# A change to a kernel

A Trainium2 kernel in Tile. Each change is traced through the code before it is run; then its result is given, and at the end why.

## The inputs

From the reference program:

~~~python
D_MODEL = 1024
BATCH = 1
SEQ = 256
DEPTH = 1
GRID_W = 64
CTX_LEN = 256
HEAD_DIM = 64
ROPE_THETA = 10000.0
NORM_EPS = 1e-6
F32 = jnp.float32
A_HEADS = 4
A_QK = HEAD_DIM
A_V = 2 * HEAD_DIM
A_QBLOCK = 128
B_HEADS = 4
B_DK = HEAD_DIM // 2
B_DV = HEAD_DIM
B_GATE_RANK = 16
B_GATE_TAU = 16.0
B_CHUNK = 64
C_HEADS = 4
C_DH = HEAD_DIM
NA_ROWS = 8
NA_COLS = 16
A_WIDTH = A_HEADS * A_V
B_WIDTH = B_HEADS * B_DV
C_WIDTH = C_HEADS * C_DH
MIX_WIDTH = A_WIDTH + B_WIDTH + C_WIDTH
IN_SIZES = (A_HEADS * 2 * A_QK, A_HEADS * 2 * A_QK, A_WIDTH,
            B_HEADS * B_DK, B_HEADS * B_DK, B_WIDTH, B_WIDTH, 2 * B_GATE_RANK,
            C_WIDTH, C_WIDTH, C_WIDTH)
IN_WIDTH = sum(IN_SIZES)
N_GROUPS = 4
EXPERTS_PER_GROUP = 8
N_EXPERTS = N_GROUPS * EXPERTS_PER_GROUP
TOP_K = 2
EXPERT_HIDDEN = 512
MOE_BLOCK = 128
DEPTH_2 = 2
CHUNK = 64
Q_BLOCK = 128
EPS = 1e-6
A_HEADS_2 = 8
A_NOPE = 64
A_ROPE = 32
A_VDIM = 64
A_QLORA = 256
A_KVLORA = 128
B_DIM = 64
POOL_CH = 64
def setup_inputs(seed=0):
    out = dict(first_inputs(seed))
    for name, value in second_inputs(seed + 1).items():
        if name != "x":
            out[name + "_2"] = value
    return out
def setup_inputs(seed=0):
    import zlib
    import numpy as np
    out = dict(_drawn_inputs(seed))
    spreads = {}
    factors = {'diff_sub_g': 3.909,
     'gla_b_decay': 3.305,
     'gla_norm_g': 5.83,
     'na_rel_bias': 50.343,
     'b_router_group': 7.248,
     'b_router_expert': 3.128,
     'q_norm_g_2': 3.09,
     'kv_norm_g_2': 3.105,
     'b_group_2': 8.0,
     'b_expert_2': 2.843,
     'final_g_2': 21.352,
     'pool_scale_2': 3.116}
    for name, (base, spread) in spreads.items():
        noise = np.random.default_rng([zlib.crc32(name.encode()), seed]).standard_normal(out[name].shape)
        drawn = base * np.exp(spread * noise) if base else spread * noise
        out[name] = jnp.asarray(drawn.astype(out[name].dtype))
    for name, factor in factors.items():
        out[name] = (out[name] * factor).astype(out[name].dtype)
    return out
~~~

## The kernel

This version passes the check below. Parts that the changes do not touch are left out, as marked.

~~~python
import math
from contextlib import ExitStack
import numpy as np
import concourse.bass as bass
import concourse.tile as tile
from concourse import mybir
from concourse._compat import with_exitstack
F32 = mybir.dt.float32
F32R = mybir.dt.float32r
I32 = mybir.dt.int32
AF = mybir.ActivationFunctionType
OP = mybir.AluOpType
# ... lines 13 to 31 left out
    def __init__(self, kind, first, n, at=0, spare=False):
        self.kind, self.first, self.n, self.at, self.spare = kind, first, n, at, spare
        self.width = 128 // n
def _plan(start, statics, wide, early, wides, pairs, late):
# ... lines 36 to 39 left out
    blocks = [Block("static", start + wide * i, wide) for i in range(lead)] + quads[:early]
    for r, halves in enumerate(wides):
        blocks += [Block("rank", r, 1, 128 * i) for i in range(halves)]
    blocks += [Block("rank", len(wides) + 2 * i, 2) for i in range(pairs)] + quads[early:]
    main = len(blocks)
    blocks += [Block("rank", len(cap) + 2 * i, 2, spare=True) for i in range(SPARE // 2)]
    return start, statics, lead, blocks, main, len(cap), cap
PLAN = {1: _plan(8, 4, 2, 3, (2, 1), 2, 2), 2: _plan(8, 8, 4, 0, (), 4, 4)}
def _layout_columns():
    sizes = [("qa", 512), ("ka", 512), ("va", 512), ("qb", 128), ("kb", 128), ("vb", 256), ("rb", 256),
             ("gb", 32), ("qn", 256), ("kn", 256), ("vn", 256)]
    cols, o = {}, 0
    for n, s in sizes:
        cols[n] = np.arange(o, o + s)
        o += s
    return cols
WIN_BLOCKS = ["kbqb", "vb", "rb", "ka0", "qa0", "ka1", "qa1", "va0", "va1", "kn", "qn", "vn"]
def _consts_main():
    i_ = np.arange(128)
    ident = np.eye(128)
# ... lines 60 to 77 left out
    return np.concatenate([ident, strict, iota1, rev8, pad], 1).astype(np.float32)
CM = {"ident": (0, 128), "strict": (128, 256), "iota1": (256, 512), "rev8": (512, 520), "key1": (520, 521),
# ... lines 80 to 82 left out
N_CM = 712
# ... lines 84 to 94 left out
    same = (u // 64) == (s // 64)
# ... lines 96 to 123 left out
    st = np.concatenate([s0, s1], 1)
# ... lines 125 to 135 left out
C2 = {"cos": (0, 256), "sin": (256, 512), "mla": (512, 896), "st": (896, 1280), "neg": (1280, 1664),
      "tri": (1664, 1792), "band": (1792, 1792 + 4 * 384)}
VEC = {}
def _vec_slots():
# ... lines 140 to 146 stand in the diff
N_VEC = _vec_slots()
def layout(inputs):
    g = {k: np.asarray(v) for k, v in inputs.items()}
    a = {}
# ... lines 151 to 155 left out
    bg = np.zeros((128, 2, 512), np.float32)
    bm = g["b_mod"][0].reshape(3, 4, 512)[1:]
    for i in range(4):
        bg[32 * i:32 * i + 2] = bm[None, :, i]
    a["bg"] = bg.reshape(128, 1024)
    cols = _layout_columns()
    order = {"kbqb": np.concatenate([cols["kb"], cols["qb"]]), "vb": cols["vb"], "rb": cols["rb"],
             "kn": cols["kn"], "qn": cols["qn"], "vn": cols["vn"]}
    for n in ("ka", "qa", "va"):
        order[n + "0"], order[n + "1"] = cols[n][:256], cols[n][256:]
    w = g["w_in"][0]
    a["win"] = np.stack([w[:, order[n]].reshape(8, 128, 256).transpose(1, 0, 2) for n in WIN_BLOCKS])
    wg = np.zeros((1024, 64), np.float32)
    wg[:, 0:16] = w[:, cols["gb"][:16]]
    wg[:, 32:48] = w[:, cols["gb"][16:]]
# ... lines 171 to 190 left out
    for l in range(2):
        w = g["w_in_2"][l]
        kr = np.tile(np.arange(384, 416), 4)
        blocks = [np.arange(0, 256), np.concatenate([np.arange(256, 384), kr])]
        blocks += [np.arange(416 + 256 * i, 416 + 256 * (i + 1)) for i in range(4)]
        win2.append(np.stack([w[:, b].reshape(8, 128, 256).transpose(1, 0, 2) for b in blocks]))
# ... lines 197 to 209 left out
    a["win2"], a["wuq2"], a["wsm2"] = np.stack(win2), np.stack(wuq2), np.stack(wsm2)
    a["wout2"] = g["w_out_2"].reshape(2, 2, 4, 128, 2, 512).transpose(0, 4, 1, 3, 2, 5).reshape(2, 4, 128, 4, 512)
    v = np.zeros((128, N_VEC), np.float32)
    def put(name, arr):
        o0, o1 = VEC[name]
        v[:arr.shape[0], o0:o1] = arr
    def col(vec):
        return vec.reshape(-1, 128).T
# ... lines 218 to 223 stand in the diff
    put("ggla", np.tile(g["gla_norm_g"][0], 2)[:, None])
    one = np.zeros((128, 1), np.float32)
    one[16] = one[48] = 1.0
    put("one", one)
    a["br"] = np.stack(br).reshape(1, 108)
    for l in range(2):
        put(f"n1g{l}", col(g["norm1_g_2"][l]))
        put(f"n2g{l}", col(g["norm2_g_2"][l]))
        put(f"qg{l}", col(g["q_norm_g_2"][l]))
        put(f"kvg{l}", col(g["kv_norm_g_2"][l]))
# ... lines 234 to 240 stand in the diff
    dc = np.clip(c[None, :] - c[:, None], -15, 15) + 15
    st = np.clip(c - 8, 0, 48)
    ok = (c[None, :] >= st[:, None]) & (c[None, :] < st[:, None] + 16)
    idx = np.where(ok, dr * 31 + dc, 15 * 31)
    rp = np.concatenate([g["na_rel_bias"][0].reshape(4, 15 * 31), np.full((4, 1), NEG, np.float32)], 1)
    a["bias"] = rp[:, idx].reshape(4, 2, 128, 256).transpose(2, 0, 1, 3)
    a["cm"], a["c1"], a["c2"] = _consts_main(), _consts_first(), _consts_second()
# ... lines 248 to 250 left out
class Stream:
    def __init__(self, nc, pool, slots, queue=None):
        self.nc, self.pool, self.free = nc, pool, list(slots)
        self.queue = queue or nc.sync
        self.specs, self.ready = [], []
        self.want, self.held = 0, []
        self.kinds = {}
    def unit(self, slot, dt=F32):
        u = Unit()
        u.slot = slot
        if self.kinds.get(slot, (None,))[0] != dt:
# ... lines 262 to 264 left out
    def add(self, src, dst=None):
        self.specs.append((src, dst))
    def pump(self):
        while self.specs:
            src, dst = self.specs[0]
            if dst is not None:
                self.queue.dma_start(dst, src)
                self.specs.pop(0)
                continue
            if not self.free:
                return
            if callable(src):
# ... lines 277 to 288 stand in the diff
    def reserve(self, n):
        self.want += n
    def borrow(self, dt=F32):
        return self.unit(self.held.pop(0), dt)
    def release(self, *units):
        for u in units:
            if self.want:
                self.want -= 1
                self.held.append(u.slot)
            else:
                self.free.append(u.slot)
        self.pump()
class K:
    pass
def _flat1(ap):
    n = len(ap.shape)
    ap = ap.rearrange("e p a b -> (e p) a b") if n == 4 else ap.rearrange("e p a -> (e p) a")
    return _flat(ap)
def _flat(ap):
    n = len(ap.shape)
# ... lines 309 to 313 left out
def hybrid_kernel(ctx: ExitStack, tc: tile.TileContext, A, out, dbg=None):
    nc = tc.nc
    pe, act, dve, pool = nc.tensor, nc.scalar, nc.vector, nc.gpsimd
    cons = ctx.enter_context(tc.tile_pool(name="cons", bufs=1))
    ringp = ctx.enter_context(tc.tile_pool(name="ringp", bufs=1))
    ctx.enter_context(tc.manual_schedule())
    def dump(name, ap):
        if dbg is not None and name in dbg:
            nc.gpsimd.dma_start(dbg[name], ap)
    def mark(label):
        if dbg is not None and "_mark" in dbg:
            dbg["_mark"](label)
    S = Stream(nc, ringp, range(RING - LENT - 1))
    lent = [S.unit(RING - LENT + i, F32R if i < 8 else F32) for i in range(LENT)]
    X = Unit()
    def take_x(u):
        X.u, X.t = u, u.t.rearrange("p (a d) -> p a d", a=2)
    take_x(S.unit(RING - LENT - 1))
    vecs = cons.tile([128, N_VEC], F32, name="vecs")
    cm = cons.tile([128, N_CM], F32, name="cm")
    S.add(A["vecs"], vecs)
    S.add(A["x"].rearrange("(a p) d -> p a d", p=128), X.t)
    S.add(A["cm"], cm)
    S.add(A["ctx"])
    S.add(_flat(A["wmod0"][0]))
    def stream_first(wgb, small):
        S.add(_flat(A["win"][0]))
        S.add(_flat(A["wgb"]), wgb)
        for u in range(1, 8):
            S.add(_flat(A["wmod0"][u]))
        for src, dst in small:
            S.add(src, dst)
        S.add(A["c1"])
        for b in range(1, 12):
            S.add(_flat(A["win"][b]))
            if 2 <= b < 10:
                S.add(A["wmod"][0, b - 2])
            if b == 9:
                S.add(A["bg"])
        S.add(_flat(A["bias"]))
        for u in range(8):
            S.add(A["wmod"][1, u])
        for u in range(4):
            S.add(_flat(A["wout"][u]))
    routes = {}
    def expert(R, u):
# ... lines 360 to 366 stand in the diff
        def get():
            if key not in routes:
                return None
            R = routes[key]
            ap = _flat1(src[bass.ds(expert(R, rank), 1)][(slice(None),) + sub])
            if rank < 2:
                return ap
            if "n" not in R.regs:
                nr = PLAN[key[0]][5]
                R.regs["n"] = nc.values_load(R.info[0:1, nr + SPARE + 1:nr + SPARE + 2], engines=[ENG.SP], min_val=0,
                                             max_val=32)
            return ap, R.regs["n"] > rank
        return get
    def add_moe(key, ups, dns, nu, nd):
        _, _, lead, blocks, NL, _, _ = PLAN[key[0]]
# ... lines 382 to 387 stand in the diff
        for p in range(NL + 1):
            if p < NL:
                add(p, ups, nu)
            if p > 0 and p != lead:
                add(p - 1, dns, nd)
            if p == lead - 1:
# ... lines 394 to 400 stand in the diff
                if b == 0:
                    S.add(A["c2"][:, 0:1792])
                if b == 1:
                    S.add(_flat(A["wuq2"][l]))
                    S.add(A["wsm2"][l])
            S.add(A["c2"][:, 1792:])
# ... lines 407 to 413 stand in the diff
        return cm[:, CM[n][0]:CM[n][1]]
    ident = cmc("ident")
    ones = cons.tile([128, 128], F32, name="ones")
    dve.memset(ones, 1.0)
# ... lines 418 to 432 left out
    def inv_root(wk, v, n, tag, tiles=None):
# ... lines 434 to 451 left out
    def transpose_cols(ps, src, dst, scale, bias, off):
        for dp in range(4):
            pt = bank(ps)
            for i in range(2):
                for a in range(2):
                    pe.transpose(pt[:, i * 256 + a * 128:i * 256 + (a + 1) * 128],
                                 src[:, a, (2 * dp + i) * 128:(2 * dp + i + 1) * 128], ident)
            for i in range(2):
# ... lines 460 to 462 left out
                if i == 0:
                    if bias is None:
                        act.activation(o, s, AF.Copy, scale=scale[:, dt:dt + 1])
                    else:
                        act.activation(o, s, AF.Identity, scale=scale[:, dt:dt + 1], bias=bias[:, dt:dt + 1])
                elif bias is None:
                    dve.tensor_scalar(o, s, scale[:, dt:dt + 1], None, op0=OP.mult)
                else:
                    dve.tensor_scalar(o, s, scale[:, dt:dt + 1], bias[:, dt:dt + 1], op0=OP.mult, op1=OP.add)
    TERMS = ((0, 0), (0, 1), (1, 0))
    def mm3(out, w, h, first, last, flip=False):
        for i, (pw, ph) in enumerate(TERMS):
# ... lines 475 to 477 left out
            pe.matmul(out, lhsT=a, rhs=b, start=first and i == 0, stop=last and i == 2, skip_group_check=True)
    def blk(t, a, hf):
        return t[:, a, hf * 512:(hf + 1) * 512]
    def inv_rms(wk, ss, n, shape, tag):
        r = wk.tile(shape, F32, name="rs" + tag)
        act.activation(r, ss, AF.Ln, scale=1.0 / n, bias=epst)
        act.activation(r, r, AF.Exp, scale=-0.5)
        return r
    BUFS = {"ps": 4, "tr": 2, "po": 2}
    def bank(ps, tag="ps"):
        return ps[tag].tile([128, 512], F32, name=tag, tag=tag, bufs=BUFS[tag])
    def banks(name):
# ... lines 490 to 493 left out
        E.ps = {"tr": low, "po": low, "ps": E.scores.enter_context(tc.tile_pool(name="psS" + name, bufs=1, space=PSUM))}
        return E
    def out_begin(ps, mixT, order):
        O = K()
        O.mixT, O.order, O.n = mixT, order, 0
        O.us = [S.take() for _ in range(4)]
        O.w = [u.t.rearrange("p (f c) -> p f c", f=4) for u in O.us]
        O.po = bank(ps, "tr")
# ... lines 502 to 507 left out
    def out_part(O, n):
        out_mm(O, O.po, 0, slice(0, 512), range(O.n, n))
# ... lines 510 to 529 left out
        R.mm = lambda: tag("mm", bufs=4 - R.nh)
# ... lines 531 to 668 left out
    def first_phase():
        with ExitStack() as es:
            wk = es.enter_context(tc.tile_pool(name="wkA", bufs=1))
# ... lines 672 to 679 left out
            lam = spareq[:, 256:384].rearrange("p (a b) -> p a b", a=2)
# ... lines 681 to 694 left out
            blocks = []
# ... lines 696 to 725 left out
            xn = b1.t.rearrange("p (a d) -> p a d", a=2)
# ... lines 727 to 765 left out
            def h_piece(dt):
                hf = wh.tile([128, 512], F32, name="hf", bufs=2)
                for i in range(2):
                    sl = slice(i * 256, (i + 1) * 256)
                    act.activation(hf[:, sl], xrs[dt // 4][:, dt % 4, sl], AF.Identity, scale=G1[:, dt, i:i + 1],
                                   bias=modT[:, 0, dt, i:i + 1])
# ... lines 772 to 1032 left out
            def g_step(i):
                for d in range(2):
# ... lines 1035 to 1041 left out
                    if i < 3:
                        last = 64 * j + (63 if d == 0 else 0)
# ... lines 1044 to 1080 left out
            bias = Unit()
# ... lines 1082 to 1226 left out
            last = proj_t(vnt, 0)
# ... lines 1228 to 1257 left out
    def moe_phase(kind, l, R, final=None):
        _, _, lead, blocks, NL, NR, _ = PLAN[kind]
        NS = NR + SPARE
        hid = 512 if kind == 1 else 256
        nf = hid // 128
        uw = 2 * hid
        nh = uw // 512
        key = (kind, l)
        with ExitStack() as es:
            wx = es.enter_context(tc.tile_pool(name=f"wkX{kind}{l}", bufs=1))
            wk = es.enter_context(tc.tile_pool(name=f"wkM{kind}{l}", bufs=1))
            es.callback(R.es.close)
            mm, y = R.mm, R.y
            mark("route")
            scale = G2 if kind == 1 else vec(f"n2g{l}")
            bias = None
            if kind == 1:
                bias = wx.tile([128, 8], F32, name="bias2")
# ... lines 1276 to 1286 left out
            def sel_p(g):
                P = wk.tile([128, 2, 256], F32R, name="P")
                i = 2 * g
                while i < min(2 * g + 2, len(blocks)):
                    blk, m = blocks[i], 1
# ... lines 1292 to 1373 left out
            def place_units():
# ... lines 1375 to 1377 left out
                for a in range(2):
                    pe.transpose(pu[0:32, 128 + a * 128:256 + a * 128], rpm[:, a], ident)
# ... lines 1380 to 1384 left out
                act.activation(R.rT, pu[0:32, 128:384], AF.Copy)
# ... lines 1386 to 1393 left out
            def gates():
                dg = wx.tile(s4, F32, name="dg")
                dve.tensor_sub(dg, lg, gm.to_broadcast(s4))
# ... lines 1397 to 1401 left out
                dve.reduce_sum(pg.rearrange("p a x o -> p a (x o)"), dg.rearrange("p a g o -> p a (g o)"), axis=AX.X)
                w1 = wx.tile(s4, F32, name="w1")
                dve.tensor_scalar(w1, e2, 1.0, None, op0=OP.add)
                dve.tensor_mul(w1, w1, pg.to_broadcast(s4))
# ... lines 1406 to 1408 left out
                dve.tensor_mul(o1, o1, w1.to_broadcast(s8))
                dve.tensor_mul(o2, o2, e2.to_broadcast(s8))
# ... lines 1411 to 1415 left out
                dve.tensor_copy(R.Gf[:, :, :, 0], cmc("tok").rearrange("p (a o) -> p a o", o=1).to_broadcast([128, 2, 32]))
            def publish():
                pq = mm()
# ... lines 1419 to 1421 left out
                routes[key] = R
                S.pump()
            def tables():
                pq = mm()
                for a in range(2):
# ... lines 1427 to 1430 left out
                    pe.transpose(pq[0:32, 256 + a * 128:384 + a * 128], R.Gd[:, a], ident)
# ... lines 1432 to 1434 left out
                act.activation(R.gT, pq[0:32, 256:512], AF.Copy)
            def unit_gates():
                pw = mm()
# ... lines 1438 to 1442 left out
                dve.tensor_copy(R.G[:, :, :, 0], cmc("tok").rearrange("p (a o) -> p a o", o=1).to_broadcast([128, 2, NS]))
            st = {}
            per = 2 if kind == 1 else 4
            def shared(p):
                return p < len(blocks) and blocks[p].at > 0
            class Ring:
# ... lines 1449 to 1451 left out
                def units(self, p, tag, n):
                    if shared(p):
                        return self.kept.pop(tag)
                    if (p, tag) == (lead - 1, "down") and self.S is S:
                        return self.kept.pop("ahead")
                    us = [self.S.take() for _ in range(n)]
                    if (p, tag) == (lead - 2, "down") and self.S is S:
                        self.kept["ahead"] = [self.S.take() for _ in range(n)]
# ... lines 1460 to 1462 left out
                def done(self, p, us):
                    if not shared(p + 1):
                        self.S.release(*us)
                def up(self, p, dt, hf):
                    if dt % per == 0 and hf == 0:
                        self.us = self.units(p, ("up", dt), blocks[p].n)
# ... lines 1469 to 1471 left out
                    if dt % per == per - 1:
                        self.done(p, self.us)
                def down(self, p, f, hf):
# ... lines 1475 to 1480 stand in the diff
                    self.done(p, self.ds)
            def reload(p, slots):
                sub = Stream(nc, ringp, slots, pool)
                sub.kinds = S.kinds
                first = blocks[p].first
                es = [nc.values_load(R.info[0:1, u:u + 1], engines=[ENG.Pool], min_val=0, max_val=31)
                      for u in (first, first + 1)]
                ups, dns = (A["up1"], A["dn1"]) if kind == 1 else (A["gu2"][l], A["dn2"][l])
                for src, n in ((ups, 8 // per), (dns, nf // 2)):
                    for i in range(n):
                        for e in es:
                            sub.add(_flat1(src[bass.ds(e, 1)][:, i]))
                sub.pump()
                return Ring(sub)
            def pair_mm(out, x_of, ws, start, stop):
                w = 128 // len(ws)
                for e, wt in enumerate(ws):
                    pe.matmul(out[w * e:w * e + w], lhsT=x_of(w * e, w * e + w), rhs=wt, start=start, stop=stop)
            def up(p, src, hooks=()):
# ... lines 1500 to 1503 left out
                for h in hooks.get(-1, ()):
                    h()
                for dt in range(8):
                    for hf in range(nh):
                        pair_mm(pu[:, hf * 512:(hf + 1) * 512], lambda a, b: xg[:, dt, c + a:c + b], src.up(p, dt, hf),
                                dt == 0, dt == 7)
                    src.up_done(p, dt)
                    for h in hooks.get(dt, ()):
# ... lines 1512 to 1517 left out
            def tr(p):
                s = st[p]
                pt = mm()
                for f in range(nf):
                    pe.transpose(pt[:, f * 128:(f + 1) * 128], s.hd[:, f * 128:(f + 1) * 128], ident)
                s.hT = wk.tile([128, nf, 128], F32, name="hdT")
                act.activation(s.hT.rearrange("p f s -> p (f s)"), pt[:, 0:hid], AF.Copy)
                gt = grp[p // 2][1]
                s.gt, s.sm = gt[:, p % 2, 1:2], wk.tile([128, 256], F32R, name="sm", bufs=2)
                dve.tensor_scalar(s.sm, iota, gt[:, p % 2, 0:1], None, op0=OP.is_equal)
            def split_y(p, hf, pd):
                s = st[p]
                end = p == NL - 1 and hf == 1
                yh = wk.tile([128, 512], F32R, name="P" if end else "yh")
                yl = wk.tile([128, 512], F32R, name="xg" if end else "yl")
                if kind == 1:
                    dve.scalar_tensor_tensor(pd, pd, s.gt, gmod[:, hf * 512:(hf + 1) * 512], op0=OP.mult, op1=OP.mult)
                    act.activation(yh, pd, AF.Copy)
                    dve.tensor_sub(yl, pd, yh.bitcast(F32))
                else:
# ... lines 1538 to 1559 stand in the diff
                    for i in range(2):
                        pe.matmul(y[2 * a + hf], lhsT=s.sm[:, a * 128:(a + 1) * 128], rhs=s.y[hf][i], start=False,
                                  stop=True, skip_group_check=True)
            def spare(p, nun):
                if p == len(blocks):
                    return
                with tc.If(nun > 2 * (p - NL)):
# ... lines 1567 to 1570 left out
                    hT = area[:, 1024:1024 + hid].rearrange("p (f s) -> p f s", f=nf)
# ... lines 1572 to 1576 left out
                    pg = mm()
                    c0 = 128 * b
                    for e in range(2):
                        for a in range(2):
                            c = c0 + 64 * e
                            pe.matmul(pg[64 * e:64 * e + 64, 0:2], lhsT=P.bitcast(F32)[:, a, c:c + 64],
                                      rhs=R.G[:, a, blocks[p].first + e], start=(a == 0), stop=(a == 1))
# ... lines 1584 to 1588 left out
                    for dt in range(8):
                        for hf in range(nh):
                            pair_mm(pu[:, hf * 512:(hf + 1) * 512], lambda u, v: xg[:, dt, c0 + u:c0 + v],
# ... lines 1592 to 1595 left out
                    pt = mm()
                    for f in range(nf):
                        pe.transpose(pt[:, f * 128:(f + 1) * 128], hd[:, f * 128:(f + 1) * 128], ident)
                    act.activation(hT.rearrange("p f s -> p (f s)"), pt[:, 0:hid], AF.Copy)
                    for hf in range(2):
                        pd = mm()
                        for f in range(nf):
                            pair_mm(pd, lambda u, v: hT[:, f, u:v], src.down(p, f, hf), f == 0, f == nf - 1)
                        if kind == 1:
                            dve.scalar_tensor_tensor(yt, pd, gt[:, 1:2], gmod[:, hf * 512:(hf + 1) * 512],
                                                     op0=OP.mult, op1=OP.mult)
                        else:
                            dve.tensor_scalar(yt, pd, gt[:, 1:2], None, op0=OP.mult)
                        for a in range(2):
                            pe.matmul(y[2 * a + hf], lhsT=smw[:, a * 128:(a + 1) * 128], rhs=yt, start=False,
                                      stop=True, skip_group_check=True)
# ... lines 1612 to 1617 stand in the diff
                               3: [gates, first[3]], 5: [tables], 7: [unit_gates]}
            else:
                first_hooks = {-1: [first[0], rank_experts, first[1]], 1: [place_units], 3: [publish, first[2]],
                               4: [gates, first[3]], 6: [tables], 7: [unit_gates]}
            ring_src = Ring(S)
            ng = (NL + 1) // 2
            ALL = [(0, 0), (1, 0), (0, 1), (1, 1)]
            for p in range(NL + 1):
                g = p // 2
                if p == NL - 2:
# ... lines 1628 to 1637 stand in the diff
                if p == 0:
                    up(p, ring_src, first_hooks)
                    sel_p(1)
                    sel_g(0)
                else:
                    up(p, ring_src)
                for z in range(2):
# ... lines 1645 to 1647 left out
                    if p >= 2 and z == 0:
                        scat(p - 2, ALL[2:])
                if p % 2 == 1 and g + 1 < ng:
                    sel_g(g + 1)
# ... lines 1652 to 1665 stand in the diff
            junk = {}
            def square(a, i, hf, on_act):
                x, o = y[2 * a + hf] if i == 0 else blk(X.t, a, hf), ss[:, a, i, hf:hf + 1]
                if on_act not in junk:
                    junk[on_act] = mm()
                if on_act:
                    act.activation(junk[on_act], x, AF.Square, scale=1.0 / 32, accum_out=o)
# ... lines 1673 to 1678 stand in the diff
                    dve.tensor_mul(blk(X.t, a, hf), y[2 * a + hf], fgu.t[:, hf * 512:(hf + 1) * 512])
            square(0, 0, 0, True)
            keep(1, 0)
            square(1, 0, 0, True)
# ... lines 1683 to 1691 left out
                square(1, 1, 1, False)
            dve.scalar_tensor_tensor(v[:, :, 0:1], ss[:, :, 0, 0:1], EPS, ss[:, :, 0, 1:2], op0=OP.add, op1=OP.add)
            if nv == 2:
                dve.tensor_add(v[:, :, 1:2], ss[:, :, 1, 0:1], ss[:, :, 1, 1:2])
# ... lines 1696 to 1703 stand in the diff
            if final == 1:
                xn = R.lu.t.rearrange("p (a d) -> p a d", a=2)
                for a, hf in ((0, 0), (0, 1), (1, 0), (1, 1)):
# ... lines 1707 to 1714 stand in the diff
        with ExitStack() as es:
            wk = es.enter_context(tc.tile_pool(name=f"wkB{l}", bufs=1))
            E = banks(f"B{l}")
            ps = E.ps
# ... lines 1719 to 1723 left out
            hl = S.borrow(F32R)
            sets = [[S.borrow(F32R) for _ in range(2)] for _ in range(2)]
            hT = [u.t.rearrange("p (k t) -> p k t", k=8) for u in (hu, hl)]
            ready = []
            def prep():
# ... lines 1729 to 1732 left out
                u = S.take()
                hi, lo = (v.t for v in sets[n % 2])
                halves = [slice(q * 1024, (q + 1) * 1024) for q in range(2)]
                for sl in halves:
                    act.activation(hi[:, sl], u.t[:, sl], AF.Copy)
                def low():
                    for sl in halves:
                        dve.tensor_sub(lo[:, sl], u.t[:, sl], hi[:, sl])
                    S.release(u)
# ... lines 1742 to 1746 left out
            S.reserve(5)
            low = prep()
            c2u = S.take()
            for a in range(2):
                dve.tensor_scalar(dg[:, a], ident, R.vrt[a][-1], None, op0=OP.mult)
            g1 = vec(f"n1g{l}")
            for dp in range(4):
                pt = bank(ps)
                for i in range(2):
                    for a in range(2):
                        pe.matmul(pt[:, i * 256 + a * 128:i * 256 + (a + 1) * 128],
                                  lhsT=X.t[:, a, (2 * dp + i) * 128:(2 * dp + i + 1) * 128], rhs=dg[:, a], start=True,
                                  stop=True)
                dts = [(dt, pt[:, i * 256:(i + 1) * 256]) for i, dt in enumerate((2 * dp, 2 * dp + 1))]
                for dt, v in dts:
                    act.activation(hT[0][:, dt], v, AF.Copy, scale=g1[:, dt:dt + 1])
                for dt, v in dts:
                    dve.scalar_tensor_tensor(hT[1][:, dt], v, g1[:, dt:dt + 1], hT[0][:, dt], op0=OP.mult,
                                             op1=OP.subtract)
            low()
            if l == 0:
                for a in range(2):
                    pool.tensor_scalar(X.t[:, a], X.t[:, a], R.vrt[a][0], None, op0=OP.mult)
            mark("inprojB")
            def block():
# ... lines 1772 to 1774 left out
                if prep.n == 2:
                    hold.uq, hold.usm = S.take(), S.take()
                return w
            def proj_d():
                w = block()
                p = bank(ps)
                for i, (pw, ph) in enumerate(TERMS):
                    for f in range(2):
                        for dt in range(8):
                            pe.matmul(p[:, f * 256:(f + 1) * 256], lhsT=w[pw][:, dt, f * 128:(f + 1) * 128],
                                      rhs=hT[ph][:, dt], start=(i == 0 and f == 0 and dt == 0),
                                      stop=(i == 2 and dt == 7), skip_group_check=True)
                return p
            def proj_t(st, a):
                if a == 0:
                    st.w, st.p = block(), bank(ps)
                for dt in range(8):
                    mm3(st.p[:, a * 256:(a + 1) * 256], lambda z: st.w[z][:, dt],
                        lambda z: hT[z][:, dt, a * 128:(a + 1) * 128], dt == 0, dt == 7, flip=True)
# ... lines 1794 to 1801 left out
            xu = S.borrow()
# ... lines 1803 to 1805 left out
            ku = S.borrow()
            qT, kT = (u.t.rearrange("p (h t) -> p h t", h=8) for u in (lu, ku))
            act.activation(sq[:, 512:768], pkv[:, 0:256], AF.Square)
            act.activation(krw[:, 0], pkv[:, 256:512], AF.Copy)
            pss = bank(ps, "tr")
# ... lines 1811 to 1903 left out
            def mla_item(h):
# ... lines 1905 to 1910 left out
                def soft():
# ... lines 1912 to 1915 left out
                    for i, sl in enumerate((slice(0, 256), slice(256, 384))):
                        dve.reduce_max(nm[:, i:i + 1], e[:, sl], axis=AX.X, negate=True)
                        act.activation(e[:, sl], e[:, sl], AF.Exp, bias=nm[:, i:i + 1], accum_out=sm[:, i:i + 1])
# ... lines 1919 to 1923 left out
                def fin():
                    p = bank(ps, "tr")
                    for i, c in enumerate((256, 0, 128)):
                        pe.transpose(p[:, i * 128:(i + 1) * 128], t.e[:, c:c + 128], ident)
                    pT = wk.tile([128, 384], F32, name="pT", bufs=2)
                    act.activation(pT, p[:, 0:384], AF.Copy)
# ... lines 1930 to 1932 left out
            def stick_item(h):
                t = Unit()
                hp = h // 2
                def score():
                    if h % 2 == 0:
                        hold.p = [bank(ps), bank(ps)]
                        for k0, n0, c0, n in ((0, 0, 0, 256), (128, 128, 256, 128)):
                            for m in range(2):
                                hs = slice(64 * m, 64 * m + 64)
# ... lines 1942 to 1944 left out
                def soft():
# ... lines 1946 to 1951 left out
                    act.activation(sp, sp, AF.Ln, bias=1.0)
                def soft2():
                    dve.scalar_tensor_tensor(t.sp, t.zm, 0.0, t.sp, op0=OP.max, op1=OP.add)
                def fin():
                    sp, zm = t.sp, t.zm
                    pc = bank(ps, "tr")
# ... lines 1958 to 1968 left out
            def pool_part(gp):
                p = bank(ps, "tr")
                for z, (c0, n) in enumerate(((0, 256), (256, 128))):
# ... lines 1972 to 1976 left out
                act.activation(dT, p[:, 0:256], AF.Copy)
                def second():
                    p = bank(ps, "tr")
                    pe.matmul(p[:, 0:256], lhsT=wsm[:, gp * 128:(gp + 1) * 128], rhs=dT, start=True, stop=True)
                    act.activation(mixT[:, 6 + gp], p[:, 0:256], AF.Copy, scale=vec(f"ps{l}")[:, gp:gp + 1])
                later.append(second)
            vst, ust = Unit(), Unit()
            def do_v(a):
                p = proj_t(vst, a)
                act.activation(vbt[:, a], p[:, a * 256:(a + 1) * 256], AF.Copy)
            def do_u(a):
                p = proj_t(ust, a)
                dve.tensor_copy(ut[:, a], p[:, a * 256:(a + 1) * 256])
                if a == 1:
                    bandu.u = S.take()
                    S.release(hu, hl, *sets[0], *sets[1])
# ... lines 1993 to 2003 left out
            S.reserve(2)
            S.release(ku, c2u, bandu.u, au, bu)
            mark("outprojB")
            dump(f"mixT2{l}", mixT)
            def finish(a, sl, po):
                dve.tensor_add(X.t[:, a, sl], X.t[:, a, sl], po)
            return out_route(2, hold.O, E, finish, wrk, brow[:, 1 + l], lu.t, lu.t, ([mu], [lu]))
    R = first_phase()
    R = moe_phase(1, 0, R, 0)
    for l in range(2):
# ... lines 2014 to 2020 stand in the diff
    from concourse.bass_utils import run_bass_kernel_spmd as _run
    a = layout(inputs)
    nc = _bacc.Bacc("TRN2", target_bir_lowering=False, num_devices=1, dynamic_dma_scratch_size=SCRATCH)
    arrays, args = {}, {}
    for name in _NAMES:
        arrays[f"in_{name}_dram"] = a[name]
        args[name] = nc.dram_tensor(f"in_{name}_dram", a[name].shape, F32, kind="ExternalInput").ap()
# ... lines 2028 to 2032 left out
~~~

## The check

Each version is built for the chip and then run in the instruction-level simulator with its race detector on. The run must end, and the outputs must be finite and agree with the reference within bounds. A version can fail by a data race, a semaphore race, a deadlock, NaN or inf, wrong values, a read of memory that it has not written, or a refusal by the build. The simulator fills memory that was never written with NaN and refuses most reads of bytes that still belong to an earlier tile. Tile gives a tile its slot at its first write; tiles of one tag take their slots in the order in which the code first writes them, while other ready work may be reordered; a deadlock over slots is found when the kernel is built.

## Change 1, to the kernel above

~~~diff
--- before.py
+++ after.py
@@ -140,7 +140,7 @@
     o = 0
     for n, s in [("c", 16), ("bmod", 48), ("g1", 8), ("g2", 8), ("gsub", 1), ("ggla", 1), ("one", 1),
                  ("n1g0", 8), ("n1g1", 8), ("n2g0", 8), ("n2g1", 8), ("qg0", 2), ("qg1", 2), ("kvg0", 1),
-                 ("kvg1", 1), ("ps0", 2), ("ps1", 2)]:
+                 ("kvg1", 1), ("ps0", 2), ("ps1", 2), ("fg0", 8), ("fg1", 8)]:
         VEC[n] = (o, o + s)
         o += s
     return o
@@ -218,6 +218,8 @@
     cc = np.stack([g["c"].reshape(8, 128), g["c_ctx"].reshape(8, 128)], -1)
     put("c", cc.transpose(1, 0, 2).reshape(128, 16))
     put("bmod", col(g["b_mod"][0]))
+    put("fg0", col(g["final_g"]))
+    put("fg1", col(g["final_g_2"]))
     put("g1", col(g["norm1_g"][0]))
     put("g2", col(g["norm2_g"][0]))
     put("gsub", col(g["diff_sub_g"][0]))
@@ -234,7 +236,6 @@
         put(f"ps{l}", col(g["pool_scale_2"][l]))
     a["vecs"] = v
     a["lam"] = g["diff_lambda"][0].reshape(1, 256)
-    a["fg"] = np.stack([g["final_g"], g["final_g_2"]])[:, None, :]
     t = np.arange(256)
     r, c = t // 64, t % 64
     dr = r[None, :] - r[:, None] + 7
@@ -277,12 +278,16 @@
                 src = src()
                 if src is None:
                     return
-            cond = None
-            if isinstance(src, tuple):
-                src, cond = src
             self.specs.pop(0)
             u = self.unit(self.free.pop(0))
-            self.queue.dma_start(u.t[:, :src.shape[1]], src, **({} if cond is None else {"cond": cond}))
+            parts = src if isinstance(src, list) else [src]
+            for j, part in enumerate(parts):
+                ap, cond = part if isinstance(part, tuple) else (part, None)
+                if len(parts) == 1:
+                    to = u.t[:, :ap.shape[1]]
+                else:
+                    to = u.t.rearrange("p (e f c) -> p e f c", e=2, f=2)[:, j]
+                self.queue.dma_start(to, ap, **({} if cond is None else {"cond": cond}))
             self.ready.append(u)
     def take(self):
         return self.ready.pop(0)
@@ -360,7 +365,17 @@
         if u not in R.regs:
             R.regs[u] = nc.values_load(R.info[0:1, u:u + 1], engines=[ENG.SP], min_val=0, max_val=31)
         return R.regs[u]
-    def piece(key, src, blk, i, sub):
+    def piece(key, src, blk, i, sub, half=None):
+        if half is not None:
+            one, two = (piece(key, src, blk, i + j, sub) for j in range(2))
+            cols = slice(512 * half, 512 * half + 512)
+            def get2():
+                got = [one(), two()]
+                if got[0] is None:
+                    return None
+                got = [g if isinstance(g, tuple) else (g, None) for g in got]
+                return [(ap.rearrange("p (f c) -> p f c", f=2)[:, :, cols], cond) for ap, cond in got]
+            return get2
         if blk.kind == "static":
             return _flat(src[blk.first + i][sub])
         rank = blk.first + i
@@ -382,6 +397,12 @@
         def add(p, src, n):
             if blocks[p].at:
                 return
+            if p >= NL - 2 and src is dns:
+                for hf in range(2):
+                    for i in range(n):
+                        for e in (0, 2):
+                            S.add(piece(key, src, blocks[p], e, (i,), hf))
+                return
             for i in range(n):
                 for e in range(blocks[p].n):
                     S.add(piece(key, src, blocks[p], e, (i,)))
@@ -394,7 +415,6 @@
                 add(p, dns, nd)
     def stream_rest():
         add_moe((1, 0), A["up1"], A["dn1"], 4, 2)
-        S.add(A["fg"][0].to_broadcast([128, 1024]))
         for l in range(2):
             for b in range(6):
                 S.add(_flat(A["win2"][l, b]))
@@ -407,7 +427,6 @@
             for u in range(4):
                 S.add(_flat(A["wout2"][l, u]))
             add_moe((2, l), A["gu2"][l], A["dn2"][l], 2, 1)
-        S.add(A["fg"][1].to_broadcast([128, 1024]))
     def vec(n):
         return vecs[:, VEC[n][0]:VEC[n][1]]
     def cmc(n):
@@ -1475,6 +1494,10 @@
                     n = blocks[p].n
                     if f == 0 and hf == 0:
                         self.ds = self.units(p, "down", n * (nf // 2))
+                    if NL - 2 <= p < NL:
+                        k = (hf * (nf // 2) + f // 2) * 2
+                        return [self.ds[k + e // 2].t.rearrange("p (e f c) -> p e f c", e=2, f=2)[:, e % 2, f % 2]
+                                for e in range(4)]
                     return [u.t.rearrange("p (k c) -> p k c", k=2)[:, f % 2, hf * 512:(hf + 1) * 512]
                             for u in self.ds[f // 2 * n:f // 2 * n + n]]
                 def down_done(self, p):
@@ -1538,22 +1561,21 @@
                     act.activation(yh, pd, AF.Copy, scale=s.gt)
                     dve.scalar_tensor_tensor(yl, pd, s.gt, yh.bitcast(F32), op0=OP.mult, op1=OP.subtract)
                 s.y[hf] = (yh, yl)
+            def down_half(p, src, hf, mid=None):
+                s = st[p]
+                if hf == 0:
+                    s.y = {}
+                pd = mm()
+                for f in range(nf):
+                    pair_mm(pd, lambda a, b: s.hT[:, f, a:b], src.down(p, f, hf), f == 0, f == nf - 1)
+                    if f == mid:
+                        scat(p, ALL[0:2])
+                split_y(p, hf, pd)
+                if hf == 1:
+                    src.down_done(p)
             def down(p, src):
-                s = st[p]
-                s.y, pds = {}, {}
-                last = p == NL - 1
-                m = 2 if last else nf
-                for z in range(0, nf, m):
-                    for hf in range(2):
-                        if z == 0:
-                            pds[hf] = mm()
-                        for f in range(z, z + m):
-                            pair_mm(pds[hf], lambda a, b: s.hT[:, f, a:b], src.down(p, f, hf), f == 0, f == nf - 1)
-                            if hf == 1 and f == (nf - 1 if last else nf // 2):
-                                scat(p, ALL[0:2])
-                        if z + m == nf:
-                            split_y(p, hf, pds[hf])
-                src.down_done(p)
+                down_half(p, src, 0)
+                down_half(p, src, 1, nf // 2)
             def scat(p, blocks):
                 s = st[p]
                 for a, hf in blocks:
@@ -1612,6 +1634,19 @@
                     src.down_done(p)
                     act.preload_act_table_set("natural_log_exp_and_others")
                     spare(p + 1, nun)
+            fgs = {}
+            def final_row():
+                if final is None:
+                    return
+                fgs[0] = S.borrow()
+                col = vec(f"fg{final}")
+                for hf in range(2):
+                    pf = mm()
+                    for k in range(4):
+                        pe.matmul(pf[:, k * 128:(k + 1) * 128],
+                                  lhsT=col[:, 4 * hf + k:4 * hf + k + 1].to_broadcast([128, 128]), rhs=ident, start=True,
+                                  stop=True)
+                    act.activation(fgs[0].t[:, hf * 512:(hf + 1) * 512], pf, AF.Copy)
             first = [lambda dp=dp: gather(0, dp) for dp in range(4)]
             if kind == 1:
                 first_hooks = {-1: [first[0], rank_experts, first[1]], 0: [place_units], 1: [publish, first[2]],
@@ -1628,10 +1663,12 @@
                     nun = nc.values_load(R.info[0:1, NS:NS + 1], engines=[ENG.PE, ENG.Activation, ENG.DVE, ENG.Pool],
                                          min_val=0, max_val=SPARE)
                 if p == NL - 1:
-                    S.reserve(5 if final == 1 else 6)
+                    S.reserve({0: 7, 1: 6}.get(final, 6))
                 if p == NL:
+                    down_half(p - 1, ring_src, 0)
                     scat(p - 2, ALL[2:])
-                    down(p - 1, ring_src)
+                    down_half(p - 1, ring_src, 1)
+                    scat(p - 1, ALL[0:2])
                     break
                 if p > 0 and p % 2 == 0 and g + 1 < ng:
                     sel_p(g + 1)
@@ -1652,14 +1689,19 @@
                 if p == NL - 1:
                     act.preload_act_table_set("natural_log_exp_and_others")
                     spare(NL, nun)
+                    tr(p)
+                    final_row()
+                    down_half(p - 1, ring_src, 0)
+                    down_half(p - 1, ring_src, 1)
+                    scat(p - 1, ALL[0:2])
+                    continue
                 if p > 0:
                     down(p - 1, ring_src)
                 tr(p)
             scat(NL - 1, ALL[2:])
             mark("moe_end")
             take_x(S.borrow())
-            if final is not None:
-                fgu = S.take()
+            fgu = fgs.get(0)
             nv = 2 if final == 0 else 1
             ss = wx.tile([128, 2, nv, 2], F32, name="ssf")
             v, r, t = (cons.tile([128, 2, nv], F32, name=f"f{c}{nv}") for c in "vrt")
@@ -1673,6 +1715,8 @@
                 else:
                     dve.scalar_tensor_tensor(junk[on_act], x, 1.0 / 1024, x, op0=OP.mult, op1=OP.mult, accum_out=o)
             def keep(a, hf):
+                if final == 1 and hf == 1:
+                    return
                 if final is None:
                     dve.tensor_copy(blk(X.t, a, hf), y[2 * a + hf])
                 else:
@@ -1696,8 +1740,6 @@
                 dve.scalar_tensor_tensor(v[:, :, 1:2], v[:, :, 0:1], EPS, v[:, :, 1:2], op0=OP.mult, op1=OP.add)
             inv_root(wx, v, 2 * nv, "", (r, t))
             vrt = [[r[:, a, i:i + 1] for i in range(nv)] for a in range(2)]
-            if final is not None:
-                S.release(fgu)
             mark("final")
             R.lu = S.unit(R.lu.slot)
             R.vrt = vrt
@@ -1707,8 +1749,11 @@
                     if hf == 0:
                         act.activation(blk(xn, a, hf), blk(X.t, a, hf), AF.Copy, scale=vrt[a][0])
                     else:
-                        dve.tensor_scalar(blk(xn, a, hf), blk(X.t, a, hf), vrt[a][0], None, op0=OP.mult)
+                        dve.scalar_tensor_tensor(blk(xn, a, hf), y[2 * a + hf], vrt[a][0], fgu.t[:, 512:1024], op0=OP.mult,
+                                                 op1=OP.mult)
                         nc.sync.dma_start(out[a * 128:(a + 1) * 128], xn[:, a])
+            if final is not None:
+                S.release(fgu)
             return R
     def second_phase(l, R):
         hu, lu = R.hu, R.lu
@@ -2014,7 +2059,7 @@
         R = second_phase(l, R)
         R = moe_phase(2, l, R, 1 if l == 1 else None)
 _NAMES = ["x", "ctx", "wmod", "wmod0", "win", "wgb", "wdec", "wout", "up1", "dn1", "gu2", "dn2", "wr1", "br", "win2", "wuq2", "wsm2",
-          "wout2", "vecs", "lam", "bg", "fg", "bias", "cm", "c1", "c2"]
+          "wout2", "vecs", "lam", "bg", "bias", "cm", "c1", "c2"]
 def kernel(**inputs):
     import concourse.bacc as _bacc
     import concourse.tile as _tile
~~~

### Trace

**Step 1. The hunks.**
- `_vec_slots`, `layout`: slots `fg0`, `fg1` (8 columns each) join `vecs`; array `fg` goes.
- `Stream.pump`: a list source fills one unit by two DMAs.
- `piece`: `half` yields two `[128, 2, 512]` parts.
- `add_moe`: the last two blocks' down weights are streamed by half. `stream_rest`: the two `fg` rows go.
- `Ring.down`: new indexing for `NL-2` and `NL-1`.
- `down_half` replaces the body of `down`, touching tags `mm`, `yh`, `yl`.
- `final_row`: PE builds the row in `mm` banks, ACT copies it to a borrowed unit.
- Loop: `S.reserve` counts; at `p == NL-1` the order is `tr(p)`, `final_row`, two `down_half`, `scat`; at `p == NL` `scat(p - 2, ALL[2:])` moves behind a `down_half`.
- Tail: `keep`, `fgu`, the last normalisation and the release move. `_NAMES` loses `fg`.

**Step 2. Vecs.** `col` of a 1024-vector gives `[128, 8]`, matching 8 columns. `N_VEC` comes from the same list, so the tile grows by 16 floats, 64 bytes per partition. `_NAMES` drops `fg` with the array. The names are written by the `vecs` DMA long before use.

**Step 3. Do the streamed halves land where they are read?** A rank piece is `[128, 2048]`; as `"p (f c)"` with f=2, c=1024, `cols` takes 512 columns. The target `u.t.rearrange("p (e f c)", e=2, f=2)[:, j]` is also `[128, 2, 512]`. Kind 1 has `nf = 4`, `nd = 2`: units in order (hf, i, e) are 2·2·2 = 8, and `self.units` takes `n * (nf // 2)` = 8 for n = 4. The reader uses `k = (hf*2 + f//2)*2` and `k + e//2`: hf=0,f=0 gives units 0,1; hf=0,f=3 gives 2,3; hf=1,f=3 gives 6,7. Kind 2 has `nd = 1`, 4 units, last index 3. That matches the stream order if the last two blocks are quads of rank kind. The `quads` construction is left out; the argument `late`, 2 and 4, agrees with it.

**Step 4. Conditions.** `get2` keeps each part's own `cond`, and both parts have the same key, so testing `got[0]` for None covers both. A skipped part leaves older unit contents, as a skipped whole unit did. The remaining lines of `unit` are left out.

**Step 5. `final_row` operands.** `lhsT` is one column broadcast to `[128, 128]`, `rhs=ident`: out[m, n] = sum over k of col[k]·ident[k, n] = col[n], the same on all m. Four matmuls fill 512 fp32 columns, one bank, disjoint columns, nothing accumulated. The Trainium skill's PSUM page limits one matmul output to a bank, and that holds. `fg` column 4·hf + k covers channels 512·hf + 128·k onward, so the row is right.

**Step 6. Does the move of `tr(p)` keep `hdT` alive for `down_half(p - 1)`?** `tr` contains `s.hT = wk.tile([128, nf, 128], F32, name="hdT")`, with no `bufs`, in the pool `wk` opened with `bufs=1`. Tiles that need more say so: `name="sm", bufs=2` in the same function. That a name is the sharing tag is shown by `name="P" if end else "yh"`, which reuses the slot of `P`.

A middle trip p runs `down(p - 1, ring_src)` and then `tr(p)`: every read of block p-1's `hT` precedes the first write of block p's. One slot suffices.

At p = NL-1 the code now runs `tr(NL-1)` first. Its `act.activation(s.hT..., pt...)` is the first write of a new `hdT` and needs the only slot. The holder is block NL-2's `hT`, still to be read by `pair_mm(pd, lambda a, b: s.hT[:, f, a:b], ...)` in `down_half(p - 1, ring_src, 0)` and `(..., 1)`, both later in the code. The slot is released after all accessors.

**Step 7. Could the wait resolve with engines running apart?** The build runs under `tc.manual_schedule()`, so the written order governs: the allocation comes before the accessors its release depends on. Even taken as engine queues, ACT would stand at the `hdT` copy until PE has done both halves of block NL-2. In kind 1, PE first has the `pf` matmuls of `final_row`. `mm` has `bufs=4 - R.nh`, at most 4 slots, and `pt`, two `pf`, `pd` for hf 0 and `pd` for hf 1 are five tiles. `pt` is freed only by the stuck ACT copy, and the `pf` copies queue behind it on ACT, whose queue is strict FIFO in the Trainium skill's TensorE page. The fifth tile never gets a slot, so PE never reaches the reads that would free `hdT`. The cycle is closed there too.

**Step 8. Does the same happen with `yh`/`yl`?** `split_y` takes `yh` and `yl` with no `bufs`. In a middle trip `down_half(p, src, 1, nf // 2)` scatters `ALL[0:2]`, the hf 0 pair, before `split_y(p, 1, pd)`, so one slot is enough. At p = NL-1, `down_half(p - 1, ring_src, 1)` is called with `mid=None`, so for block NL-2 (`end` is False) `split_y` hf 1 first-writes `yh` while the hf 0 `yh` still waits for `scat(p - 1, ALL[0:2])` written after it. ACT needs PE's scatter. In the printed order this is a second cycle.

**Step 9. And at p = NL?** `down_half(NL-1, ring_src, 0)` writes `yh` (`end` needs hf 1), while block NL-2's hf 1 pair is read by the later `scat(p - 2, ALL[2:])`. The removed order scattered first. This is a third instance.

**Step 10. `sm`, counts, tail.** `sm` has two slots: `tr(NL-1)` makes the second live one, since `scat(NL-3, ALL[2:])` runs beside `up`. `S.reserve` rises from 6 to 7 for final 0 and 5 to 6 for final 1, one for the new borrow. For final 1, `keep` skips hf 1, and the last step reads `y[2 * a + hf]` from PSUM with `fgu` from SBUF: one PSUM tensor input, legal on VectorE. `fgu` is released after that use.

**Step 11. Weighing.** The streaming and the row are sound on the printed lines. The single-slot `hdT` is claimed before its holder's last readers, certain in the first MoE phase and on every schedule, and met before the `yh` cycles. The forecast is a slot deadlock, found when the kernel is built.

Verdict before the run: it deadlocks (chance of passing: 4 in 100).

### Result

The version deadlocked.

~~~text
DeadlockException: Deadlock detected!
Tile hdT_5451 (needed by I-5452, InstActivation from kernel.py::1547) is waiting for a slot of tag 'hdT' (without tag= or offset=, a tile's tag is its name) of pool 'wkM10' (bufs=1); all of that tag's slots are held by hdT_4111.
Tile mm_5461 (needed by I-5462, InstMatmult from kernel.py::1646) is waiting for a slot of tag 'mm' (without tag= or offset=, a tile's tag is its name) of pool 'psMA' (bufs=2); all of that tag's slots are held by mm_5446, mm_5455.
If the tiles on a line above must be live at the same time, raise bufs= for their tag or give some of them another tag.
  line 2074, in kernel: with _tile.TileContext(nc) as tc:
~~~

## Trying a fix

Step 6 found it. hdT_5451 in `wkM10` is the last block's `tr`; hdT_4111 is block NL-2's, not yet read. mm_5446 and mm_5455 are `pt` and the first `pf`, mm_5461 the second. Restoring read-before-reuse order, also for steps 8 and 9, needs no memory.

~~~diff
--- before.py
+++ after.py
@@ -1666,6 +1666,6 @@
                     S.reserve({0: 7, 1: 6}.get(final, 6))
                 if p == NL:
+                    scat(p - 2, ALL[2:])
                     down_half(p - 1, ring_src, 0)
-                    scat(p - 2, ALL[2:])
                     down_half(p - 1, ring_src, 1)
                     scat(p - 1, ALL[0:2])
@@ -1690,10 +1690,5 @@
                     act.preload_act_table_set("natural_log_exp_and_others")
                     spare(NL, nun)
-                    tr(p)
                     final_row()
-                    down_half(p - 1, ring_src, 0)
-                    down_half(p - 1, ring_src, 1)
-                    scat(p - 1, ALL[0:2])
-                    continue
                 if p > 0:
                     down(p - 1, ring_src)
~~~

Block NL-2 now goes through `down` and then `tr(p)`, so `hdT` is read out first, and each `yh`/`yl` pair is scattered before its slot is rewritten. The last block's second pair still uses `P` and `xg`. The order of stream takes, borrows and releases is unchanged, and no tile grows. What remains is a value or conditional-load fault in the half-wise streaming or the new row, which the deadlock would have hidden. Chance of passing: 84 in 100.

The patched version passed the check.

The run confirms that the build completes and the values agree; the patched version was not run on a chip. The patch cures the fault for the check, but adds more order than needed: "also for steps 8 and 9" treats as faults two waits that close no cycle. It gives up the early `tr(p)` and the later `scat` placements of steps 8 and 9. The half-wise streaming and `final_row` passed together; no run tested either alone.

## Why change 1 failed

The rule, from the message and the code: when all of its tag's slots are held, a tile waits at its first write until a slot's holder has had its last access. That is a deadlock only if one of the accesses still owed to the holder cannot run until that write has run, whether it stands behind it in a queue or waits for it through other tiles.

The waiting `hdT` alone stops ACT. Tag `mm`, with two slots in the first MoE phase, closes the ring. `pt` can be freed only by the stuck copy, and the copy that would free the first `pf` stands behind it on ACT. The second `pf` is a third tile, so PE stops before the reads in `down_half` that would free `hdT`.

Before the change `down(p - 1, ring_src)` ran ahead of `tr(p)`. The old `hT` was read out first, and `final_row` did not yet exist. Putting `tr(p)` behind the down product is what cures the cycle, and the `pf` copies then follow no blocked copy.

On a chip. The build stops while the instructions are being ordered, so no program exists and nothing reaches a chip.

The trace in hindsight. Step 6 decided it, and step 7's engine-by-engine half found the `mm` part.

Step 7's "the written order governs" is not a sufficient cause: the message also lists a PE matmul stuck on `mm`. Its "The fifth tile never gets a slot" is false: tag `mm` has two slots here, and the third tile, the second `pf`, is stuck.

Step 8's "a second cycle" and step 9's "a third instance" are false, and step 11's "the `yh` cycles" repeats the error. There the `yh` write waits on ACT, but the `scat` that frees the slot needs no new `mm` tile. Both `pd` matmul groups of step 8, and the one of step 9, can run ahead of it, so PE reaches it. The patched version reorders both places, which by these queues was not needed for the cure.

Steps 3 and 4 rested on left-out lines (`quads`, `unit`); the passing run settles their doubts for the simulator.

To carry over. When a change moves a first write of a single-slot tile ahead of the previous holder's reads on another engine, follow both engines' queues: count the tiles of the shared PSUM tag that the reader must obtain before those reads, and which of them only the blocked engine can free.
